# A change to a kernel

A Trainium2 kernel in Tile for eight cores. Each change is traced through the code before it is run; then its result is given, and at the end why.

## The inputs

From the reference program:

~~~python
D_MODEL = 1024
BATCH = 1
SEQ = 2048
DEPTH = 1
CHUNK = 64
N_MIXERS = 4
EXPAND = 2
D_INNER = EXPAND * D_MODEL
EPS = 1e-6
CONV_K = 31
FOX_HEAD_DIM = 128
FOX_HEADS = D_INNER // FOX_HEAD_DIM
QUERY_BLOCK = 128
GLA_HEADS = 4
GLA_KEY_DIM = D_INNER // 2
GLA_DK = GLA_KEY_DIM // GLA_HEADS
GLA_DV = D_INNER // GLA_HEADS
GLA_GATE_RANK = 16
GLA_GATE_NORM = 16.0
LRU_CONV_K = 4
LRU_BLOCKS = 16
LRU_BLOCK_W = D_INNER // LRU_BLOCKS
LRU_C = 8.0
kernel_name = "hybrid_interleaved_conv_fox_gla_rglru"
_drawn_inputs = setup_float32
def setup_float32(seed: int = 0) -> dict:
    key = jax.random.key(0)
    ks = iter(jax.random.split(key, 40))
    f32 = jnp.float32
    def nrm(shape, scale):
        return jax.random.normal(next(ks), shape, f32) * scale
    def gain(shape):
        return 1.0 + nrm(shape, 0.01)
    n0, n1, n2, n3 = _count(0), _count(1), _count(2), _count(3)
    E, D = D_INNER, D_MODEL
    a0 = jax.random.uniform(next(ks), (n3, E), f32, 0.9, 0.999)
    s = a0 ** (1.0 / LRU_C)
    lam = jnp.log(s) - jnp.log1p(-s)
    return {
        "x": nrm((BATCH, SEQ, D), 1.0),
        "norm_g": gain((DEPTH, D)),
        "final_g": gain((D,)),
        "conv_w_in": nrm((n0, D, 3 * E), D ** -0.5),
        "conv_w_dw": nrm((n0, CONV_K, E), CONV_K ** -0.5),
        "conv_b_dw": nrm((n0, E), 0.02),
        "conv_ln_g": gain((n0, E)),
        "conv_ln_b": nrm((n0, E), 0.02),
        "conv_w_out": nrm((n0, E, D), E ** -0.5),
        "fox_w_in": nrm((n1, D, 4 * E + FOX_HEADS), D ** -0.5),
        "fox_b_f": 2.0 + nrm((n1, FOX_HEADS), 0.5),
        "fox_w_out": nrm((n1, E, D), E ** -0.5),
        "gla_w_in": nrm((n2, D, 2 * GLA_KEY_DIM + 2 * E), D ** -0.5),
        "gla_w_g1": nrm((n2, D, GLA_GATE_RANK), D ** -0.5),
        "gla_w_g2": nrm((n2, GLA_GATE_RANK, GLA_KEY_DIM), GLA_GATE_RANK ** -0.5),
        "gla_b_g": nrm((n2, GLA_KEY_DIM), 0.02),
        "gla_gn_g": gain((n2, GLA_DV)),
        "gla_w_out": nrm((n2, E, D), E ** -0.5),
        "lru_w_in": nrm((n3, D, 2 * E), D ** -0.5),
        "lru_w_conv": nrm((n3, LRU_CONV_K, E), LRU_CONV_K ** -0.5),
        "lru_b_conv": nrm((n3, E), 0.02),
        "lru_w_a": nrm((n3, LRU_BLOCKS, LRU_BLOCK_W, LRU_BLOCK_W), LRU_BLOCK_W ** -0.5),
        "lru_b_a": nrm((n3, E), 0.02),
        "lru_w_x": nrm((n3, LRU_BLOCKS, LRU_BLOCK_W, LRU_BLOCK_W), LRU_BLOCK_W ** -0.5),
        "lru_b_x": nrm((n3, E), 0.02),
        "lru_lam": lam,
        "lru_w_out": nrm((n3, E, D), E ** -0.5),
    }
def setup_float32(seed=0):
    import zlib
    import numpy as np
    out = dict(_drawn_inputs(seed))
    spreads = {}
    factors = {'norm_g': 24.663,
     'final_g': 200.0,
     'conv_b_dw': 46.43,
     'conv_ln_g': 200.0,
     'conv_ln_b': 129.333}
    for name, (base, spread) in spreads.items():
        noise = np.random.default_rng([zlib.crc32(name.encode()), seed]).standard_normal(out[name].shape)
        drawn = base * np.exp(spread * noise) if base else spread * noise
        out[name] = __import__('jax').numpy.asarray(drawn.astype(out[name].dtype))
    for name, factor in factors.items():
        out[name] = (out[name] * factor).astype(out[name].dtype)
    return out
def setup_inputs():
    return {k: jnp.asarray(v).astype(jnp.bfloat16) for k, v in setup_float32(0).items()}
~~~

## The kernel

This version passes the check below.

~~~python
import concourse.bass as bass
import concourse.tile as tile
from concourse import mybir
from concourse.libnrt import ArmIdentity, CoreAddress, get_dma_mask_from_physical
from concourse.masks import make_identity
from concourse.replica_groups import logical_to_physical_core_id
F32 = mybir.dt.float32
BF16 = mybir.dt.bfloat16
ALU = mybir.AluOpType
ACT = mybir.ActivationFunctionType
GROUPS = [list(range(8))]
D = 1024
E = 2048
K = 31
EPS = 1e-6
def input_shard_spec():
    all8 = ("core_a", "core_b", "hbm")
    return {
        "conv_w_dw": (None, None, all8),
        "conv_b_dw": (None, all8),
    }
def kernel(tc: tile.TileContext, ins: dict, outs: list) -> None:
    nc = tc.nc
    x, w_in, w_out = ins["x"], ins["conv_w_in"], ins["conv_w_out"]
    w_dw, b_dw = ins["conv_w_dw"], ins["conv_b_dw"]
    out = outs[0]
    pid = nc.sync.partition_id()
    def after(dma, inst, why):
        tc.add_manual_dep(
            dma.ins, inst.ins.name,
            mybir.DependencyInfo(mybir.DependencyClass.Sync, mybir.DependencyReason.DATA), reason=why,
        )
    with (
        tc.tile_pool(name="const", bufs=1) as cp,
        tc.tile_pool(name="work", bufs=2) as wp,
        tc.tile_pool(name="ps_ab", bufs=3, space=bass.MemoryType.PSUM) as ps_ab,
        tc.tile_pool(name="ps_co", bufs=3, space=bass.MemoryType.PSUM) as ps_co,
        tc.tile_pool(name="ps_m", bufs=2, space=bass.MemoryType.PSUM) as ps_m,
    ):
        xo = cp.tile([128, 2, D], BF16, name="xo")
        for h in range(2):
            nc.sync.dma_start(out=xo[:, h, :], in_=x[0, bass.ds(pid * 128 + h * 1024, 128), :])
        gbr = cp.tile([32, 128], BF16, name="gbr")
        gnr = cp.tile([8, 128], BF16, name="gnr")
        nc.scalar.dma_start(out=gnr[:], in_=ins["norm_g"][0].rearrange("(a p) -> a p", p=128))
        w_in_k = w_in[0].rearrange("(k p) n -> p k n", p=128)
        w_out_k = w_out[0].rearrange("(k p) n -> p k n", p=128)
        wg = cp.tile([128, 8, E], BF16, name="wg")
        wab = cp.tile([128, 8, 2, 256], BF16, name="wab", tag="wab")
        wo = cp.tile([128, 16, D], BF16, name="wo")
        def load_wab(g):
            return nc.sync.dma_start(out=wab[:, :, g, :], in_=w_in_k[:, :, bass.ds(pid * 256 + g * E, 256)])
        def load_wg(lo, hi):
            return nc.sync.dma_start(out=wg[:, :, lo:hi], in_=w_in_k[:, :, 2 * E + lo : 2 * E + hi])
        load_wg(0, 256)
        load_wab(1)
        load_wg(256, 512)
        order = tc.manual_schedule(engines={mybir.EngineType.PE, mybir.EngineType.Pool})
        order.__enter__()
        head = tc.manual_schedule(engines={mybir.EngineType.DVE, mybir.EngineType.Activation})
        head.__enter__()
        mhalf = cp.tile([128, 1], F32, name="mhalf")
        nc.vector.memset(mhalf[:], -0.5)
        zw = wp.tile([128, 512], BF16, name="zw", tag="v")
        nc.vector.memset(zw[:], 0.0)
        ident = cp.tile([128, 128], BF16, name="ident")
        make_identity(nc, ident[:])
        tri = wp.tile([128, 128], BF16, name="tri", tag="t1", bufs=4)
        nc.gpsimd.memset(tri[:], 0.5)
        nc.gpsimd.affine_select(
            out=tri[:], in_=tri[:], compare_op=ALU.is_ge, fill=0.0, base=0, pattern=[[1, 128]], channel_multiplier=-1
        )
        onesb = cp.tile([128, 128], BF16, name="onesb")
        nc.vector.memset(onesb[:], 1.0)
        V = cp.tile([128, 64], BF16, name="V")
        nc.vector.memset(V[:], 0.0)
        warm = cp.tile([128, 1], F32, name="warm")
        nc.scalar.activation(warm[:], mhalf[:], ACT.Silu)
        wdw = cp.tile([32, 256], BF16, name="wdw")
        nc.scalar.dma_start(out=wdw[0:K, :], in_=w_dw[0])
        pw = ps_ab.tile([128, 512], F32, name="pw", tag="ab")
        def keep_warm(n):
            for i in range(n):
                nc.tensor.matmul(pw[:], lhsT=zw[:, 0:128], rhs=zw[:], start=True, stop=True)
        keep_warm(13)
        W = cp.tile([128, 2, 64, 128], BF16, name="W")
        def zero_w(eng, i):
            return eng.memset(W[:, i // 4, (i % 4) * 16 : (i % 4) * 16 + 16, :].bitcast(F32), 0.0)
        for i in range(4):
            zero_w(nc.gpsimd, i)
        big = cp.tile([128, 4, 64], BF16, name="bigp")
        idq = ident[:].rearrange("p (c j) -> p c j", c=4)
        nc.vector.tensor_copy(big[:, :, 2:34], idq)
        nc.vector.tensor_copy(big[:, :, 34:64], idq[:, :, 0:30])
        nc.vector.tensor_copy(big[:, :, 0:2], idq[:, :, 30:32])
        pm = cp.tile([128, 32, 4, 32], BF16, name="pm", tag="vT")
        ba = big[:]
        nc.vector.tensor_copy(pm[:], bass.AP(ba.tensor, ba.offset + 1, [ba.ap[0], (1, 32), (64, 4), (1, 32)]))
        for i in range(4, 5):
            zero_w(nc.vector, i)
        def rstd_of(ms, add, tag):
            r = wp.tile([128, 1], F32, name="rs_" + tag, tag="rs_" + tag)
            ms2 = wp.tile([128, 1], F32, name="ms_" + tag, tag="ms_" + tag)
            nc.vector.tensor_scalar(ms2[:], ms, add, None, ALU.add)
            nc.gpsimd.tensor_tensor(out=r[:], in0=ms2[:], in1=mhalf[:], op=ALU.pow)
            return r
        def w_taps(blk):
            pes = []
            for q16 in range(2):
                pe = ps_co.tile([128, 16, 32], F32, name="pe", tag="co")
                pes.append(pe)
                for qq in range(16):
                    q = q16 * 16 + qq
                    nc.tensor.matmul(
                        pe[:, qq, :], lhsT=pm[:, 31 - q].rearrange("p c j -> p (c j)"),
                        rhs=V[:, blk * 32 : blk * 32 + 32], start=True, stop=True,
                    )
            return pes
        def w_fill(blk, pes):
            Em = wp.tile([128, 2, 32, 32], BF16, name="Em", tag="Em", bufs=1)
            for q16 in range(2):
                qs = slice(q16 * 16, q16 * 16 + 16)
                for m in range(2):
                    nc.vector.tensor_tensor(
                        out=Em[:, m, :, qs],
                        in0=pes[q16][:].rearrange("p q j -> p j q"),
                        in1=mask[:, m, qs].unsqueeze(1).to_broadcast([128, 32, 16]),
                        op=ALU.mult,
                    )
            for cg in range(4):
                ps = slice(cg * 32, cg * 32 + 32)
                dst = W[ps, :, blk * 32 : blk * 32 + 32, cg * 32 : cg * 32 + 32]
                if cg < 3:
                    nc.vector.tensor_copy(dst, Em[ps])
                else:
                    nc.scalar.activation(dst, Em[ps], ACT.Copy)
        pgb = ps_m.tile([128, 8], BF16, name="pgb", tag="m")
        nc.tensor.transpose(pgb[:], gnr[:], ident[0:8, 0:8])
        gb = cp.tile([128, 40], F32, name="gb")
        hno = cp.tile([128, 2, 2, 8, 64], BF16, name="hno")
        hnb = [cp.tile([128, 2, 8, 512], BF16, name=f"hnb{h}", tag=f"hna{h}") for h in range(2)]
        hna = [[hnb[h][:, c] for c in range(2)] for h in range(2)]
        ya = [[cp.tile([128, 8, 128], BF16, name=f"ya{h}{b}") for b in range(2)] for h in range(2)]
        ys = [[cp.tile([128, 8, 128], BF16, name=f"ys{h}{b}", tag=f"ys{h}{b}") for b in range(2)] for h in range(2)]
        early = tc.collective(
            replica_groups=GROUPS,
            shared_outs=[t[:] for t in hnb] + [t[:] for p in ya for t in p],
            sems=8,
        )
        cc = early.__enter__()
        def send(i, dst, src, **pattern):
            inc = cc.remote_dma_broadcast_einops(dst, src, remote_sem=cc.sems[i], **pattern)
            cc.wait_inc(cc.sems[i], inc, acquire=[dst])
        rx = []
        def row_sums(h):
            sq = wp.tile([128, D], BF16, name="sq", tag="sq", bufs=1)
            ss = wp.tile([128, 2], F32, name="ss", tag="ss")
            nc.scalar.activation(
                sq[:, 0:512], xo[:, h, 0:512], ACT.Square, scale=1.0 / 32.0, accum_out=ss[:, 0:1]
            )
            nc.vector.scalar_tensor_tensor(
                sq[:, 512:1024], xo[:, h, 512:1024], 1.0 / D, xo[:, h, 512:1024], ALU.mult, ALU.mult,
                accum_out=ss[:, 1:2],
            )
            nc.vector.tensor_scalar(ss[:, 1:2], ss[:, 1:2], EPS, None, ALU.add)
            return ss
        ss0 = row_sums(0)
        rx.append(rstd_of(ss0[:, 0:1], ss0[:, 1:2], "x"))
        ss1 = row_sums(1)
        nc.vector.tensor_copy(gb[:, 32:40], pgb[:])
        nc.scalar.dma_start(out=gbr[0:16, :], in_=ins["conv_ln_g"][0].rearrange("(a p) -> a p", p=128))
        nc.scalar.dma_start(out=gbr[16:32, :], in_=ins["conv_ln_b"][0].rearrange("(a p) -> a p", p=128))
        bbc = cp.tile([128, 256], BF16, name="bbc")
        nc.scalar.dma_start(out=bbc[:], in_=b_dw[0:1, :].to_broadcast([128, 256]))
        pts = []
        sg = cp.tile([128, 2, 2, 8, 128], BF16, name="sg")
        def gate(cb, hs):
            pg = ps_m.tile([128, 2, 128], F32, name="pg", tag="m")
            n = len(hs)
            for k in range(8):
                nc.tensor.matmul(
                    pg[:, 0:n, :], lhsT=wg[:, k, cb * 128 : cb * 128 + 128],
                    rhs=hno[:, hs[0] : hs[0] + n, :, k, :], start=(k == 0), stop=(k == 7),
                )
            nc.scalar.activation(sg[:, hs[0] : hs[0] + n, cb % 2, cb // 2, :], pg[:, 0:n, :], ACT.Silu)
        def scale_rows(h):
            hn = wp.tile([128, D], BF16, name="hn", tag="hn")
            nc.vector.tensor_scalar(hn[:], xo[:, h, :], rx[h][:], None, ALU.mult)
            pt = ps_m.tile([128, 8, 128], BF16, name="pt", tag="m")
            pts.append(pt)
            for k in range(8):
                nc.tensor.transpose(pt[:, k, :], hn[:, k * 128 : (k + 1) * 128], ident[:])
        def share_rows(h):
            for c in range(2):
                cp_hn = nc.vector.tensor_tensor(
                    out=hno[:, h, c], in0=pts[h][:, :, c * 64 : c * 64 + 64],
                    in1=gb[:, 32:40].unsqueeze(2).to_broadcast([128, 8, 64]), op=ALU.mult,
                )
                send(h * 2 + c, hna[h][c], hno[:, h, c].rearrange("p k t -> p (k t)"), repeat="R p f -> S p R f")
                if h == 0 and c == 0:
                    after(load_wab(0), cp_hn, "first gather first")
        keep_warm(4)
        scale_rows(0)
        rx.append(rstd_of(ss1[:, 0:1], ss1[:, 1:2], "x"))
        keep_warm(5)
        share_rows(0)
        for cb in range(2):
            gate(cb, [0])
        scale_rows(1)
        mask = cp.tile([128, 2, 32], BF16, name="mask")
        for cg in range(4):
            ps = slice(cg * 32, cg * 32 + 32)
            nc.vector.tensor_copy(
                V[cg * 32 : cg * 32 + K, :].rearrange("k (b j) -> k b j", b=2),
                wdw[0:K, :].rearrange("k (b c j) -> k b c j", b=2, c=4)[:, :, cg, :],
            )
            nc.vector.tensor_copy(mask[ps, 0, :], tri[ps, cg * 32 : cg * 32 + 32])
        nc.vector.tensor_scalar(mask[:, 1, :], mask[:, 0, :], -1.0, 0.5, ALU.mult, ALU.add)
        pes0 = w_taps(0)
        share_rows(1)
        biasT = cp.tile([128, 2, 32], BF16, name="biasT")
        for cg in range(4):
            ps = slice(cg * 32, cg * 32 + 32)
            nc.vector.tensor_copy(biasT[ps], bbc[ps, :].rearrange("k (b c j) -> k b c j", b=2, c=4)[:, :, cg, :])
        identf = cp.tile([128, 128], F32, name="identf")
        nc.vector.tensor_copy(identf[:], ident[:])
        for cb in range(2, 4):
            gate(cb, [0])
        for cb in range(4):
            gate(cb, [1])
        pgb2 = ps_m.tile([128, 32], BF16, name="pgb2", tag="m")
        nc.tensor.transpose(pgb2[:], gbr[:], ident[0:32, 0:32])
        nc.vector.tensor_copy(gb[:, 0:32], pgb2[:])
        for i in range(5, 8):
            zero_w(nc.vector, i)
        w_fill(0, pes0)
        head.__exit__(None, None, None)
        vT = cp.tile([128, 2, 65, 32], BF16, name="vT", tag="vT")
        nc.vector.memset(vT[:, :, 0, :], 0.0)
        tanhs = []
        def ab(h, blk, c):
            hr = hna[h][c].rearrange("p r (k t) -> p k r t", k=8)
            pa = ps_ab.tile([128, 512], F32, name="pa", tag="ab")
            pb = ps_ab.tile([128, 512], F32, name="pb", tag="ab")
            for g, pp in ((1, pb), (0, pa)):
                for k in range(8):
                    nc.tensor.matmul(
                        pp[:], lhsT=wab[:, k, g, blk * 128 : blk * 128 + 128],
                        rhs=hr[:, k], start=(k == 0), stop=(k == 7),
                    )
            th = wp.tile([128, 512], F32, name="th", tag="th")
            tanhs.append(nc.scalar.activation(th[:], pb[:], ACT.Tanh, scale=0.5))
            v = wp.tile([128, 512], BF16, name="v", tag="v")
            nc.vector.scalar_tensor_tensor(v[:], th[:], 1.0, pa[:], ALU.add, ALU.mult)
            dst = vT[:, blk, 1 + h * 32 : 33 + h * 32, :].rearrange("p (r c i) j -> p r c (i j)", r=8, c=2)[:, :, c, :]
            nc.vector.transpose(dst, v[:].rearrange("p (r t) -> p r t", r=8))
        def conv(h, blk):
            yv = wp.tile([128, 32, 32], BF16, name="yv", tag="hn")
            for jh in range(2):
                pc = ps_co.tile([128, 16, 32], F32, name="pc", tag="co")
                for jj in range(16):
                    j = jh * 16 + jj
                    for m in range(2):
                        nc.tensor.matmul(
                            pc[:, jj, :], lhsT=W[:, m, blk * 32 + j, :],
                            rhs=vT[:, blk, h * 32 + 1 - m : h * 32 + 33 - m, j],
                            start=(m == 0), stop=(m == 1),
                        )
                nc.vector.tensor_tensor(
                    out=yv[:, :, jh * 16 : jh * 16 + 16].rearrange("p b j -> p j b"),
                    in0=pc[:],
                    in1=biasT[:, blk, jh * 16 : jh * 16 + 16].unsqueeze(2).to_broadcast([128, 16, 32]),
                    op=ALU.add,
                )
            nc.vector.transpose(ys[h][blk][:].rearrange("p s t -> p (s t)"), yv[:].rearrange("p b j -> p (b j)"))
            send(
                4 + h * 2 + blk, ya[h][blk][:].rearrange("p s t -> p (s t)"), ys[h][blk][:].rearrange("p s t -> p (s t)"),
                rearrange="R p (S f) -> S p (R f)", sizes={"f": 128},
            )
        z = [None, None]
        bc = [None, None]
        stat = [None, None]
        def sums(h):
            y = ya[h]
            pgm = ps_m.tile([128, 128], F32, name="pgm", tag="m")
            psm = ps_co.tile([128, 4], F32, name="psm", tag="co")
            for i in range(16):
                nc.tensor.matmul(
                    psm[:, 0:1], lhsT=y[i // 8][:, i % 8, :], rhs=onesb[:, 0:1], start=(i == 0), stop=(i == 15)
                )
            for i in range(16):
                yc = y[i // 8][:, i % 8, :]
                nc.tensor.matmul(pgm[:], lhsT=yc, rhs=yc, start=(i == 0), stop=(i == 15))
            dg = wp.tile([128, 128], F32, name="dg", tag="dg")
            st = wp.tile([128, 3], F32, name="st", tag="st")
            dm = wp.tile([128, 2, 128], BF16, name="dm", tag="dm")
            nc.vector.tensor_scalar(st[:, 0:1], psm[:, 0:1], 1.0 / E, None, ALU.mult)
            nc.vector.tensor_tensor(out=st[:, 1:2], in0=st[:, 0:1], in1=st[:, 0:1], op=ALU.mult)
            nc.vector.scalar_tensor_tensor(
                dg[:], pgm[:], 1.0 / E, identf[:], ALU.mult, ALU.mult, accum_out=st[:, 2:3]
            )
            ms = wp.tile([128, 1], F32, name="ms_y", tag="ms_y")
            nc.vector.tensor_scalar(ms[:], st[:, 2:3], st[:, 1:2], EPS, ALU.subtract, ALU.add)
            rs = wp.tile([128, 1], F32, name="rs_y", tag="rs_y")
            nc.gpsimd.tensor_tensor(out=rs[:], in0=ms[:], in1=mhalf[:], op=ALU.pow)
            nc.vector.tensor_scalar(dm[:, 0, :], identf[:], st[:, 0:1], None, ALU.mult)
            nc.vector.tensor_scalar(dm[:, 1, :], identf[:], rs[:], None, ALU.mult)
            stat[h] = dm
        def spread(h):
            dm = stat[h]
            pbc = ps_m.tile([128, 2, 128], F32, name="pbc", tag="m")
            b = wp.tile([128, 2, 128], BF16, name="bc", tag="bc")
            nc.tensor.matmul(pbc[:], lhsT=onesb[:], rhs=dm[:], start=True, stop=True)
            nc.vector.tensor_copy(b[:], pbc[:])
            bc[h] = b
        def normalise(h, qs):
            b = bc[h]
            if z[h] is None:
                z[h] = [cp.tile([128, 8, 128], BF16, name=f"z{h}{b}", tag=f"ys{h}{b}") for b in range(2)]
            for q in qs:
                rs = slice(q * 2, q * 2 + 2)
                for blk in range(2):
                    t1 = wp.tile([128, 2, 128], BF16, name="t1", tag="t1", bufs=4)
                    nc.vector.tensor_tensor(
                        out=t1[:], in0=ya[h][blk][:, rs, :], in1=b[:, 0:1, :].to_broadcast([128, 2, 128]),
                        op=ALU.subtract,
                    )
                    nc.vector.tensor_tensor(
                        out=t1[:], in0=t1[:], in1=b[:, 1:2, :].to_broadcast([128, 2, 128]), op=ALU.mult
                    )
                    t2 = wp.tile([128, 2, 128], BF16, name="t2", tag="t2", bufs=4)
                    for i in range(2):
                        cb = (q * 2 + i) * 2 + blk
                        nc.scalar.activation(
                            t2[:, i, :], t1[:, i, :], ACT.Silu, bias=gb[:, 16 + cb : 17 + cb], scale=gb[:, cb : cb + 1]
                        )
                    nc.vector.tensor_tensor(out=z[h][blk][:, rs, :], in0=t2[:], in1=sg[:, h, blk, rs, :], op=ALU.mult)
        po = [[None, None], [None, None]]
        def resid(h):
            for dh in range(2):
                pool, tag = (ps_ab, "ab") if h == 0 else (ps_co, "co")
                po[h][dh] = pool.tile([128, 512], F32, name="po", tag=tag)
                nc.tensor.matmul(
                    po[h][dh][:], lhsT=ident[:], rhs=xo[:, h, dh * 512 : dh * 512 + 512], start=True, stop=False
                )
        def proj(h, cbs, dhs):
            for cb in cbs:
                for dh in dhs:
                    nc.tensor.matmul(
                        po[h][dh][:], lhsT=z[h][cb % 2][:, cb // 2, :], rhs=wo[:, cb, dh * 512 : dh * 512 + 512],
                        start=False, stop=(cb == 15),
                    )
        fg = cp.tile([128, D], BF16, name="fg")
        def finish(h):
            of = [wp.tile([128, 512], F32, name=f"of{dh}", tag="th") for dh in range(2)]
            ss = wp.tile([128, 2], F32, name="ss2", tag="ss2")
            ob = wp.tile([128, D], BF16, name="ob", tag="hn")
            for dh in range(2):
                ds = slice(dh * 512, dh * 512 + 512)
                sq = wp.tile([128, 512], BF16, name="sq2", tag="sq", bufs=1)
                nc.scalar.activation(sq[:], po[h][dh][:], ACT.Square, scale=1.0 / 32.0, accum_out=ss[:, dh : dh + 1])
                nc.vector.tensor_tensor(out=of[dh][:], in0=po[h][dh][:], in1=fg[:, ds], op=ALU.mult)
                if dh == 0:
                    nc.vector.tensor_scalar(ss[:, 0:1], ss[:, 0:1], EPS, None, ALU.add)
            r = rstd_of(ss[:, 1:2], ss[:, 0:1], "o")
            nc.vector.tensor_scalar(ob[:, 0:512], of[0][:], r[:], None, ALU.mult)
            if h == 0:
                nc.vector.tensor_scalar(ob[:, 512:1024], of[1][:], r[:], None, ALU.mult)
            else:
                nc.scalar.activation(ob[:, 512:1024], of[1][:], ACT.Copy, scale=r[:])
            gather_to_root(h, ob)
        def gather_to_root(h, ob):
            dst = og[h]
            arriving = {}
            for k in range(8):
                me = ArmIdentity(k, n=128)
                root = logical_to_physical_core_id(me.logical - me.logical % 8, 0)
                if me.pa.phys != root:
                    arriving[me.logical % 8] = get_dma_mask_from_physical(me.pa.phys, root).bit_count()
            for arm in tc.SwitchCoreId([mybir.EngineType.Pool], n=128):
                rank = arm.logical % 8
                root = logical_to_physical_core_id(arm.logical - rank, arm.node_id_4)
                if rank:
                    to = CoreAddress.from_physical(root)
                    late.remote_dma(
                        dst[:, rank], ob[:], remote_sem=late.sems[rank if h else 0], pid=to.pnc, routing_id=to.rid,
                        dma_engine_mask=get_dma_mask_from_physical(arm.pa.phys, root),
                    )
                elif h == 0:
                    late.wait_entry_barrier(synchronizes=[dst[:]])
                    late.wait_inc(late.sems[0], sum(arriving.values()), acquire=[dst[:]])
                else:
                    for r in range(1, 8):
                        late.wait_inc(late.sems[r], arriving[r], acquire=[dst[:, r]])
            rows = out[0, h * 1024 : h * 1024 + 1024, :].rearrange("(r p) f -> p r f", p=128)
            with tc.If(pid == 0):
                nc.sync.dma_start(out=rows[:, 0, :], in_=ob[:])
                if h == 0:
                    nc.sync.dma_start(out=rows[:, 1:8, :], in_=dst[:, 1:8, :])
                else:
                    for r in (1, 2, 4, 5, 6, 7, 3):
                        nc.sync.dma_start(out=rows[:, r, :], in_=dst[:, r, :])
        ab(0, 0, 0)
        w_fill(1, w_taps(1))
        for lo, hi in ((512, 1024), (1024, 1536), (1536, 2048)):
            after(load_wg(lo, hi), tanhs[0], "gathers first")
        for c in range(4):
            after(
                nc.sync.dma_start(out=wo[:, c * 4 : (c + 1) * 4, :], in_=w_out_k[:, c * 4 : (c + 1) * 4, :]),
                tanhs[0], "gathers first",
            )
        after(
            nc.sync.dma_start(out=fg[:], in_=ins["final_g"][:].unsqueeze(0).to_broadcast([128, D])),
            tanhs[0], "gathers first",
        )
        ab(0, 1, 0)
        ab(0, 0, 1)
        ab(0, 1, 1)
        conv(0, 0)
        for cb in range(4, 8):
            gate(cb, [0])
        conv(0, 1)
        for cb in range(8, 16):
            gate(cb, [0])
        ab(1, 0, 0)
        sums(0)
        ab(1, 0, 1)
        spread(0)
        normalise(0, [0, 1])
        ab(1, 1, 0)
        conv(1, 0)
        normalise(0, [2, 3])
        ab(1, 1, 1)
        resid(0)
        proj(0, range(0, 4), [0, 1])
        conv(1, 1)
        proj(0, range(4, 16), [0, 1])
        sums(1)
        for cb in range(4, 11):
            gate(cb, [1])
        spread(1)
        for cb in range(11, 16):
            gate(cb, [1])
        normalise(1, [0, 1, 2, 3])
        early.__exit__(None, None, None)
        og = [cp.tile([128, 8, 1024], BF16, name=f"og{h}", tag=f"hna{h}") for h in range(2)]
        late_cm = tc.collective(replica_groups=GROUPS, shared_outs=[t[:] for t in og], sems=8)
        late = late_cm.__enter__()
        finish(0)
        resid(1)
        proj(1, range(0, 12), [0, 1])
        proj(1, range(12, 16), [0])
        proj(1, range(12, 16), [1])
        with tc.manual_schedule(engines={mybir.EngineType.DVE, mybir.EngineType.Activation}):
            finish(1)
        late_cm.__exit__(None, None, None)
        order.__exit__(None, None, None)
~~~

## The check

Each version is built for the chip and then run in the instruction-level simulator with its race detector on. The run must end, and the outputs must be finite and agree with the reference within bounds. A version can fail by a data race, a semaphore race, a deadlock, NaN or inf, wrong values, a read of memory that it has not written, or a refusal by the build. The simulator fills memory that was never written with NaN and refuses most reads of bytes that still belong to an earlier tile. Tile gives a tile its slot at its first write; tiles of one tag take their slots in the order in which the code first writes them, while other ready work may be reordered; a deadlock over slots is found when the kernel is built.

## Change 1, to the kernel above

~~~diff
--- before.py
+++ after.py
@@ -25,6 +25,7 @@
     w_dw, b_dw = ins["conv_w_dw"], ins["conv_b_dw"]
     out = outs[0]
     pid = nc.sync.partition_id()
+    pid_v = nc.vector.partition_id()
     def after(dma, inst, why):
         tc.add_manual_dep(
             dma.ins, inst.ins.name,
@@ -82,7 +83,11 @@
         def keep_warm(n):
             for i in range(n):
                 nc.tensor.matmul(pw[:], lhsT=zw[:, 0:128], rhs=zw[:], start=True, stop=True)
-        keep_warm(13)
+        keep_warm(9)
+        pgb = ps_m.tile([128, 8], BF16, name="pgb", tag="m")
+        nc.tensor.transpose(pgb[:], gnr[:], ident[0:8, 0:8])
+        gb = cp.tile([128, 40], F32, name="gb")
+        keep_warm(9)
         W = cp.tile([128, 2, 64, 128], BF16, name="W")
         def zero_w(eng, i):
             return eng.memset(W[:, i // 4, (i % 4) * 16 : (i % 4) * 16 + 16, :].bitcast(F32), 0.0)
@@ -134,9 +139,6 @@
                     nc.vector.tensor_copy(dst, Em[ps])
                 else:
                     nc.scalar.activation(dst, Em[ps], ACT.Copy)
-        pgb = ps_m.tile([128, 8], BF16, name="pgb", tag="m")
-        nc.tensor.transpose(pgb[:], gnr[:], ident[0:8, 0:8])
-        gb = cp.tile([128, 40], F32, name="gb")
         hno = cp.tile([128, 2, 2, 8, 64], BF16, name="hno")
         hnb = [cp.tile([128, 2, 8, 512], BF16, name=f"hnb{h}", tag=f"hna{h}") for h in range(2)]
         hna = [[hnb[h][:, c] for c in range(2)] for h in range(2)]
@@ -167,7 +169,6 @@
         ss0 = row_sums(0)
         rx.append(rstd_of(ss0[:, 0:1], ss0[:, 1:2], "x"))
         ss1 = row_sums(1)
-        nc.vector.tensor_copy(gb[:, 32:40], pgb[:])
         nc.scalar.dma_start(out=gbr[0:16, :], in_=ins["conv_ln_g"][0].rearrange("(a p) -> a p", p=128))
         nc.scalar.dma_start(out=gbr[16:32, :], in_=ins["conv_ln_b"][0].rearrange("(a p) -> a p", p=128))
         bbc = cp.tile([128, 256], BF16, name="bbc")
@@ -188,6 +189,8 @@
             nc.vector.tensor_scalar(hn[:], xo[:, h, :], rx[h][:], None, ALU.mult)
             pt = ps_m.tile([128, 8, 128], BF16, name="pt", tag="m")
             pts.append(pt)
+            if h == 0:
+                nc.vector.tensor_copy(gb[:, 32:40], pgb[:])
             for k in range(8):
                 nc.tensor.transpose(pt[:, k, :], hn[:, k * 128 : (k + 1) * 128], ident[:])
         def share_rows(h):
@@ -199,7 +202,6 @@
                 send(h * 2 + c, hna[h][c], hno[:, h, c].rearrange("p k t -> p (k t)"), repeat="R p f -> S p R f")
                 if h == 0 and c == 0:
                     after(load_wab(0), cp_hn, "first gather first")
-        keep_warm(4)
         scale_rows(0)
         rx.append(rstd_of(ss1[:, 0:1], ss1[:, 1:2], "x"))
         keep_warm(5)
@@ -230,10 +232,10 @@
             gate(cb, [1])
         pgb2 = ps_m.tile([128, 32], BF16, name="pgb2", tag="m")
         nc.tensor.transpose(pgb2[:], gbr[:], ident[0:32, 0:32])
-        nc.vector.tensor_copy(gb[:, 0:32], pgb2[:])
         for i in range(5, 8):
             zero_w(nc.vector, i)
         w_fill(0, pes0)
+        nc.vector.tensor_copy(gb[:, 0:32], pgb2[:])
         head.__exit__(None, None, None)
         vT = cp.tile([128, 2, 65, 32], BF16, name="vT", tag="vT")
         nc.vector.memset(vT[:, :, 0, :], 0.0)
@@ -351,55 +353,85 @@
                         start=False, stop=(cb == 15),
                     )
         fg = cp.tile([128, D], BF16, name="fg")
-        def finish(h):
+        arriving = {}
+        for k in range(8):
+            place = ArmIdentity(k, n=128)
+            home = logical_to_physical_core_id(place.logical - place.logical % 8, 0)
+            if place.pa.phys != home:
+                arriving[place.logical % 8] = get_dma_mask_from_physical(place.pa.phys, home).bit_count()
+        def to_root(dst, src, sem_of, waits, barrier=None):
+            for arm in tc.SwitchCoreId([mybir.EngineType.Pool], n=128):
+                rank = arm.logical % 8
+                home = logical_to_physical_core_id(arm.logical - rank, arm.node_id_4)
+                if rank:
+                    to = CoreAddress.from_physical(home)
+                    late.remote_dma(
+                        dst(rank), src, remote_sem=late.sems[sem_of(rank)], pid=to.pnc, routing_id=to.rid,
+                        dma_engine_mask=get_dma_mask_from_physical(arm.pa.phys, home),
+                    )
+                else:
+                    if barrier is not None:
+                        late.wait_entry_barrier(synchronizes=[barrier])
+                    for sem, count, ap in waits:
+                        late.wait_inc(late.sems[sem], count, acquire=[ap])
+        def square_sum(h, dh, ss):
+            sq = wp.tile([128, 512], BF16, name="sq2", tag="sq", bufs=1)
+            nc.scalar.activation(sq[:], po[h][dh][:], ACT.Square, scale=1.0 / 32.0, accum_out=ss[:, dh : dh + 1])
+        def rows_of(h):
+            return out[0, h * 1024 : h * 1024 + 1024, :].rearrange("(r p) f -> p r f", p=128)
+        def finish_first():
             of = [wp.tile([128, 512], F32, name=f"of{dh}", tag="th") for dh in range(2)]
             ss = wp.tile([128, 2], F32, name="ss2", tag="ss2")
             ob = wp.tile([128, D], BF16, name="ob", tag="hn")
             for dh in range(2):
                 ds = slice(dh * 512, dh * 512 + 512)
-                sq = wp.tile([128, 512], BF16, name="sq2", tag="sq", bufs=1)
-                nc.scalar.activation(sq[:], po[h][dh][:], ACT.Square, scale=1.0 / 32.0, accum_out=ss[:, dh : dh + 1])
-                nc.vector.tensor_tensor(out=of[dh][:], in0=po[h][dh][:], in1=fg[:, ds], op=ALU.mult)
+                square_sum(0, dh, ss)
+                nc.vector.tensor_tensor(out=of[dh][:], in0=po[0][dh][:], in1=fg[:, ds], op=ALU.mult)
                 if dh == 0:
                     nc.vector.tensor_scalar(ss[:, 0:1], ss[:, 0:1], EPS, None, ALU.add)
             r = rstd_of(ss[:, 1:2], ss[:, 0:1], "o")
-            nc.vector.tensor_scalar(ob[:, 0:512], of[0][:], r[:], None, ALU.mult)
-            if h == 0:
-                nc.vector.tensor_scalar(ob[:, 512:1024], of[1][:], r[:], None, ALU.mult)
-            else:
-                nc.scalar.activation(ob[:, 512:1024], of[1][:], ACT.Copy, scale=r[:])
-            gather_to_root(h, ob)
-        def gather_to_root(h, ob):
-            dst = og[h]
-            arriving = {}
-            for k in range(8):
-                me = ArmIdentity(k, n=128)
-                root = logical_to_physical_core_id(me.logical - me.logical % 8, 0)
-                if me.pa.phys != root:
-                    arriving[me.logical % 8] = get_dma_mask_from_physical(me.pa.phys, root).bit_count()
-            for arm in tc.SwitchCoreId([mybir.EngineType.Pool], n=128):
-                rank = arm.logical % 8
-                root = logical_to_physical_core_id(arm.logical - rank, arm.node_id_4)
-                if rank:
-                    to = CoreAddress.from_physical(root)
-                    late.remote_dma(
-                        dst[:, rank], ob[:], remote_sem=late.sems[rank if h else 0], pid=to.pnc, routing_id=to.rid,
-                        dma_engine_mask=get_dma_mask_from_physical(arm.pa.phys, root),
-                    )
-                elif h == 0:
-                    late.wait_entry_barrier(synchronizes=[dst[:]])
-                    late.wait_inc(late.sems[0], sum(arriving.values()), acquire=[dst[:]])
-                else:
-                    for r in range(1, 8):
-                        late.wait_inc(late.sems[r], arriving[r], acquire=[dst[:, r]])
-            rows = out[0, h * 1024 : h * 1024 + 1024, :].rearrange("(r p) f -> p r f", p=128)
+            for dh in range(2):
+                nc.vector.tensor_scalar(ob[:, dh * 512 : dh * 512 + 512], of[dh][:], r[:], None, ALU.mult)
+            dst = og[0]
+            to_root(
+                lambda rank: dst[:, rank], ob[:], lambda rank: 0,
+                [(0, sum(arriving.values()), dst[:])], barrier=dst[:],
+            )
             with tc.If(pid == 0):
-                nc.sync.dma_start(out=rows[:, 0, :], in_=ob[:])
-                if h == 0:
-                    nc.sync.dma_start(out=rows[:, 1:8, :], in_=dst[:, 1:8, :])
-                else:
-                    for r in (1, 2, 4, 5, 6, 7, 3):
-                        nc.sync.dma_start(out=rows[:, r, :], in_=dst[:, r, :])
+                nc.sync.dma_start(out=rows_of(0)[:, 0, :], in_=ob[:])
+                nc.sync.dma_start(out=rows_of(0)[:, 1:8, :], in_=dst[:, 1:8, :])
+        ob1 = cp.tile([128, D + 2], BF16, name="ob1")
+        ss1o = cp.tile([128, 2], F32, name="ss1o")
+        def finish_left():
+            square_sum(1, 0, ss1o)
+            nc.vector.tensor_tensor(out=ob1[:, 0:512], in0=po[1][0][:], in1=fg[:, 0:512], op=ALU.mult)
+            nc.vector.tensor_scalar(ss1o[:, 0:1], ss1o[:, 0:1], EPS, None, ALU.add)
+            dst = og[1]
+            to_root(lambda rank: dst[:, rank, 0:512], ob1[:, 0:512], lambda rank: rank, [])
+        def finish_right():
+            of = wp.tile([128, 512], F32, name="of", tag="th")
+            ms = wp.tile([128, 1], F32, name="ms_o", tag="ms_o")
+            rcol = ob1[:, D : D + 2].bitcast(F32)
+            square_sum(1, 1, ss1o)
+            nc.vector.tensor_tensor(out=of[:], in0=po[1][1][:], in1=fg[:, 512:1024], op=ALU.mult)
+            nc.vector.tensor_scalar(ms[:], ss1o[:, 1:2], ss1o[:, 0:1], None, ALU.add)
+            nc.gpsimd.tensor_tensor(out=rcol, in0=ms[:], in1=mhalf[:], op=ALU.pow)
+            nc.vector.tensor_scalar(ob1[:, 512:768], of[:, 0:256], rcol, None, ALU.mult)
+            nc.scalar.activation(ob1[:, 768:1024], of[:, 256:512], ACT.Copy, scale=rcol)
+            dst = og[1]
+            to_root(
+                lambda rank: dst[:, rank, 512 : D + 2], ob1[:, 512 : D + 2], lambda rank: rank,
+                [(rank, 2 * arriving[rank], dst[:, rank]) for rank in range(1, 8)],
+            )
+            rows = rows_of(1)
+            for arm in tc.Switch({mybir.EngineType.SP: pid, mybir.EngineType.DVE: pid_v}, 8):
+                if arm == 0:
+                    for rank in (0, 1, 2, 4, 5, 6, 7, 3):
+                        tile_ = ob1[:] if rank == 0 else dst[:, rank]
+                        nc.vector.tensor_scalar(
+                            tile_[:, 0:512], tile_[:, 0:512], tile_[:, D : D + 2].bitcast(F32), None, ALU.mult
+                        )
+                        nc.sync.dma_start(out=rows[:, rank, :], in_=tile_[:, 0:D])
         ab(0, 0, 0)
         w_fill(1, w_taps(1))
         for lo, hi in ((512, 1024), (1024, 1536), (1536, 2048)):
@@ -434,24 +466,27 @@
         resid(0)
         proj(0, range(0, 4), [0, 1])
         conv(1, 1)
-        proj(0, range(4, 16), [0, 1])
+        proj(0, range(4, 12), [0, 1])
+        for cb in range(4, 8):
+            gate(cb, [1])
         sums(1)
-        for cb in range(4, 11):
+        for cb in range(8, 12):
             gate(cb, [1])
         spread(1)
-        for cb in range(11, 16):
+        for cb in range(12, 16):
             gate(cb, [1])
+        proj(0, range(12, 16), [0, 1])
         normalise(1, [0, 1, 2, 3])
         early.__exit__(None, None, None)
-        og = [cp.tile([128, 8, 1024], BF16, name=f"og{h}", tag=f"hna{h}") for h in range(2)]
+        og = [cp.tile([128, 8, 1024 + 2 * h], BF16, name=f"og{h}", tag=f"hna{h}") for h in range(2)]
         late_cm = tc.collective(replica_groups=GROUPS, shared_outs=[t[:] for t in og], sems=8)
         late = late_cm.__enter__()
-        finish(0)
+        finish_first()
         resid(1)
-        proj(1, range(0, 12), [0, 1])
-        proj(1, range(12, 16), [0])
-        proj(1, range(12, 16), [1])
+        proj(1, range(0, 16), [0])
+        proj(1, range(0, 16), [1])
+        finish_left()
         with tc.manual_schedule(engines={mybir.EngineType.DVE, mybir.EngineType.Activation}):
-            finish(1)
+            finish_right()
         late_cm.__exit__(None, None, None)
         order.__exit__(None, None, None)
~~~

### Trace

1. The diff, hunk by hunk.
- `pid_v`: a core-id register on the Vector engine.
- `keep_warm(13)` becomes 9, the `pgb` transpose, then 9; the later `keep_warm(4)` goes. Touches the `pw` bank (tag ab) and `pgb` (tag m).
- The `gb[:, 32:40]` copy moves into `scale_rows(0)`; the `gb[:, 0:32]` copy moves behind `w_fill(0, pes0)`.
- `finish`/`gather_to_root` become `to_root`, `finish_first`, `finish_left`, `finish_right`. New tiles are `ob1` [128,1026] and `ss1o`; `late.sems[rank]` now gets two sends; a `tc.Switch` runs on SP and DVE.
- `proj(0, ...)` and the second-half gates are reordered.
- `og[1]` grows to 8 x 1026; `proj(1)` runs the left half, then the right.

2. `pgb` under tag m, two slots. `pgb` takes one and `pt` of h=0 the other. The first `gate` needs the slot of `pgb`. Is the reader issued before the need? DVE in `head` runs hn, then `tensor_copy(gb[:, 32:40], pgb[:])`, before `share_rows(0)` multiplies by `gb[:, 32:40]`. The copy waits only for the transpose, which needs `gnr` (scalar DMA) and `ident` (Pool), both written earlier. No cycle, and `gb` is written before use.

3. `pgb2` keeps its slot through `w_fill(0, pes0)`. The next tag-m writer after the head is `gate(4, [0])`, behind `conv(0, 0)`. The copy depends on the PE transpose alone. `gb[:, 0:32]` is first read by the Silu calls of `normalise(0, ...)`, much later. Closed.

4. The PE order at the end. `proj(0, range(12, 16))` reads `z[0]` for q=3, written by `normalise(0, [2, 3])` earlier. `po[0]` sits in two ab slots and no `ab()` follows `resid(0)`. The accumulation stays open while the PE writes other banks, which the Trainium skill's PSUM page allows, since `first_mm` clears only the bank it writes. Gates cover cb 4-7, 8-11, 12-15, so all of `sg[:, 1]` exists before `normalise(1, ...)`. `pgm`, `pbc` and the gates rotate over two m slots, each with an ACT or DVE reader that needs no later PE instruction.

5. SBUF space, because the kernel is nearly full. Const, in bytes with 32-byte padding: xo 4096, gbr and gnr 512, wg 32768, wab 8192, wo 32768, mhalf and warm 64, ident and onesb 512, V 128, wdw 512, W 32768, bigp 512, vT 8320, gb 160, hno 4096, hna0 16384, hna1 16416, ya 8192, ys 8192, bbc 512, sg 8192, mask and biasT 256, identf 512, fg 2048, ob1 2080, ss1o 32. That makes 188224. That makes 24128. The total is 212352, against about 208 KiB (about 212,800): about 500 bytes are left. The Trainium skill's SBUF page gives that limit as approximate, so this is narrow but fits.

6. Alignment of the travelling scale. `ob1[:, D : D + 2].bitcast(F32)` starts at byte 2048. In `og[1]` the row is 2052 bytes = 4 x 513, so rank 1 has its scalar at 4100, rank 4 at 10256 and rank 7 at 16412, all multiples of 4. The tile ends at 16416. Pool writes `rcol` in SBUF from SBUF inputs, and DVE and ACT use it as a [128,1] fp32 scalar. Legal.

7. Semaphores. For rank 3, `finish_left` sends columns 0:512 to `sems[3]` and `finish_right` sends 512:1026 to `sems[3]`. With a mask of n bits each adds n. Can a mix of partial completions satisfy a wait early? The DMA page of the Trainium skill warns of exactly this for a wait on part of the count. Here the left call passes `[]`, and the sole wait is `2 * arriving[rank]`, the total of both, so it passes only after both land. `sems[0]` serves only h=0, with the sum over seven ranks. Closed for ranks 1, 3 and 7 alike.

8. Pool order on rank 0: the pow of `finish_first`, the entry barrier and the h=0 wait, an empty left arm, the pow into `rcol`, then seven waits. Senders need only their own data and the barrier; none waits for the later work of rank 0. No cross-core cycle. `og[1]` reuses the slot of `hnb[1]`, last read by `ab(1, 1, 1)` before `late` is entered.

9. In-place writes of `ob1`. On ranks 1-7 the left DMA reads 0:512 while `finish_right` writes 512:768 (DVE), 768:1024 (ACT) and 1024:1026 (Pool): disjoint. The write of `tile_[:, 0:512]` lies in arm 0 of the Switch, and rank 0 sends nothing. Is there an overlap on any real core? None. For `dst[:, rank]` the acquire covers all 1026 columns before DVE scales them, and each SP DMA depends on its DVE write. `dst[:, 0]` is never read, since rank 0 uses `ob1`.

10. Values. `square_sum(1, 0, ss1o)` gives half the mean square, EPS is added once, and `ms` adds the right half, then the power -0.5. The left half is stored as bf16 po*fg, scaled by the row's own scalar on rank 0: one extra bf16 rounding. The right half is scaled locally, and the root's loop touches only 0:512, so nothing is scaled twice.

11. Banks at the end. ACT Square and the DVE multiply both read `po[1][0]` while the PE fills `po[1][1]`, another bank; Tile serialises two engines on one bank. `of` takes a th slot after `of0` is consumed. `sq2` has one slot, with writers on ACT alone.

12. Weighing. No certain fault emerges. The riskiest access is the root's in-place scaling of `dst[:, rank]`, closed by `(rank, 2 * arriving[rank], dst[:, rank])`. What remains doubtful is the margin of about 500 bytes and how the builder treats a two-engine `tc.Switch` with empty arms, which the printed lines do not show. The forecast is that the version passes.

Verdict before the run: it passes the check (chance of passing: 75 in 100).

### Result

The version produced NaN or inf.

~~~text
concourse.bass_interp.WorkerFailure: Worker process crashed during simulation: 2 (exit code 1), 4 (exit code 1)
Worker 2 raised bass_rust.NonfiniteError: ob1_411 has 1 nan elements, 0.0015199416342412452%
(The other workers' errors are in this exception's `raised`, and on stderr.)
~~~

## Trying a fix

The message reports worker 2 with 1 NaN element in `ob1_411`, a share of 0.00152%. One in 128 x 514 = 65792 is that share, so the operand read is likely `ob1[:, 512 : D + 2]`, the source of the second send in `finish_right`. `rcol` stores an fp32 scale over bf16 columns 1024 and 1025. Its low 16 bits, read as bf16, are an arbitrary mantissa pattern, and on one row they encode NaN. The scale itself is finite. Worker 4's text is cut. The line `lambda rank: dst[:, rank, 512 : D + 2], ob1[:, 512 : D + 2], lambda rank: rank,` set it off. A repair must move those bytes under a dtype in which each is finite. An fp32 view at both ends does so and keeps the scale exact; a bf16 scale would round it.

~~~diff
--- before.py
+++ after.py
@@ -421,5 +421,5 @@
             dst = og[1]
             to_root(
-                lambda rank: dst[:, rank, 512 : D + 2], ob1[:, 512 : D + 2], lambda rank: rank,
+                lambda rank: dst[:, rank, 512 : D + 2].bitcast(F32), ob1[:, 512 : D + 2].bitcast(F32), lambda rank: rank,
                 [(rank, 2 * arriving[rank], dst[:, rank]) for rank in range(1, 8)],
             )
~~~

The view has 257 fp32 words: 256 pairs of bf16 values, whose upper half is finite and sets the exponent, and the finite scale. Every start, 1024 + 2052 x rank at the root, is a multiple of 4. Bytes, engine masks and counts stay as they were. The new risk is that `remote_dma` may not accept a bitcast view of a shared output; the final `tc.Switch` may also hide a second fault. Passing remains the likelier outcome. Chance of passing: 82 in 100.

The patched version passed the check.

The run confirms that the fp32 views at both ends pass the check and that `remote_dma` accepts them; the patched version was not run on a chip. The patch only quiets the check: bytes, order and counts stay as they were, and the scale was already used as fp32. Nothing is given up. The final stores read `tile_[:, 0:D]`, without the scale, so the printed code shows no other place to mend.

## Why change 1 failed

The rule comes from the message: the simulator judges what a send reads under the dtype of the operand, whatever the bytes mean to a later reader. Before the change, `ob` and `og` held BF16 results alone, and the scale `r` stayed in an F32 tile that was never sent.

On a chip only the checker objects: the send copies BF16 to BF16 and moves the bits unchanged.

The trace in hindsight. Step 6 stopped short. It tested `ob1[:, D : D + 2].bitcast(F32)` for alignment and for a legal fp32 scalar, then wrote "Legal". It looked only at the readers that use F32. Step 7 followed the send of the same bytes only for its semaphore count, and step 10 checked how the scale is computed and applied, not the bit pattern of its halves. The declaration `cp.tile([128, D + 2], BF16, name="ob1")`, the bitcast and the send, taken together with the check's listing of NaN or inf as a failure, showed the risk.

Step 8 also errs: it lists the h=0 wait and "seven waits" in Pool's order. Those `late.wait_inc` calls themselves hold no engine; later accesses to the acquired `dst` wait. Its finding of no cycle is unaffected.

The byte total of step 5 recounts to 212352, and the scalar offsets of step 6 recount correctly too. The doubt of step 12 about the two-engine `tc.Switch` did not matter: the patched version keeps it. Step 12 also named the wrong access as the riskiest: the root's in-place scaling stays in the patched version.

To carry over. When a change packs an fp32 value into a BF16 tile through a bitcast, check each instruction or DMA that reads those bytes under the tile's own dtype: a finite fp32 can have a half that is a BF16 NaN pattern, and the simulator reports it.
